# A change to a kernel

A Trainium2 kernel in Tile. Each change is traced through the code before it is run; then its result is given, and at the end why.

## The inputs

From the reference program:

~~~python
D_MODEL = 1024
BATCH = 1
SEQ = 128
DEPTH = 2
DEC_BATCH = 1
DEC_SEQ = 512
PAST_LEN = 128
GRID_W = 64
N_EVEN = (DEPTH + 1) // 2
N_ODD = DEPTH // 2
MIX_A = D_MODEL // 2
A_GROUP = 16
A_GROUPS = MIX_A // A_GROUP
S5_N = 64
MIX_B = D_MODEL - MIX_A
NA_HEADS = 8
NA_HD = MIX_B // NA_HEADS
NA_KH = 8
NA_KW = 16
QBLK = 128
DN_HEADS = 8
DN_DK = D_MODEL // DN_HEADS
DN_DV = D_MODEL // DN_HEADS
DN_CONV = 5
DN_CHUNK = 64
D_FF = 4 * D_MODEL
EPS = 1e-6
kernel_name = "hybrid_s5_natten_gdn_diffusion_step"
~~~

The reference program's inputs, by name, type and shape:

~~~text
x_prompt: float32 [1, 128, 1024]
x_sample: float32 [1, 512, 1024]
c: float32 [1, 1024]
cache_na_k: float32 [1, 1, 128, 8, 64]
cache_na_v: float32 [1, 1, 128, 8, 64]
state_s5_re: float32 [1, 1, 2, 32, 64]
state_s5_im: float32 [1, 1, 2, 32, 64]
state_dn: float32 [1, 1, 2, 8, 128, 128]
c_ctx: float32 [1024]
norm_mix_g: float32 [2, 1024]
norm_ff_g: float32 [2, 1024]
w_mod: float32 [2, 1024, 6144]
b_mod: float32 [2, 6144]
w_ff1: float32 [2, 1024, 4096]
w_ff2: float32 [2, 4096, 1024]
w_in_e: float32 [1, 1024, 2048]
w_out_e: float32 [1, 1024, 1024]
s5_lam_re: float32 [1, 2, 32, 64]
s5_lam_im: float32 [1, 2, 32, 64]
s5_log_dt: float32 [1, 2, 32]
s5_b_re: float32 [1, 2, 32, 64, 16]
s5_b_im: float32 [1, 2, 32, 64, 16]
s5_c_re: float32 [1, 2, 32, 16, 64]
s5_c_im: float32 [1, 2, 32, 16, 64]
s5_d: float32 [1, 512]
s5_w_glu: float32 [1, 512, 512]
s5_b_glu: float32 [1, 512]
na_rpb: float32 [1, 8, 15, 31]
w_in_o: float32 [1, 1024, 4128]
dn_conv_w: float32 [1, 5, 3072]
dn_a_log: float32 [1, 2, 8]
dn_dt_bias: float32 [1, 2, 8]
dn_norm_g: float32 [1, 128]
w_out_o: float32 [1, 1024, 1024]
final_norm_g: float32 [1024]
~~~

## The kernel

This version passes the check below. Parts that the changes do not touch are left out, as marked.

~~~python
import contextlib
import math
import numpy as np
import concourse.bacc as bacc
import concourse.bass as bass
import concourse.tile as tile
from concourse import mybir
from concourse.bass_utils import run_bass_kernel_spmd
F32 = mybir.dt.float32
F32R = mybir.dt.float32r
I32 = mybir.dt.int32
AF = mybir.ActivationFunctionType
# ... lines 13 to 16 left out
T = 640
HB = 320
EPS = 1e-6
NEG = -1e30
MAGIC = 12582912.0
HALVES = (slice(0, 320), slice(320, 640))
PARTS = (((slice(0, 128), 0), (slice(128, 320), 1)), ((slice(320, 640), 1),))
def _blk(w):
    k, n = w.shape
    return np.ascontiguousarray(w.reshape(k // 128, 128, n // 128, 128).transpose(2, 1, 0, 3))
def _blk256(w):
    k, n = w.shape
# ... lines 29 to 32 left out
def layout(i):
# ... lines 34 to 61 left out
    cw = np.concatenate(cols)
    ab = np.zeros((1024, 128), f)
    for n, s in enumerate((4096, 4104, 4112, 4120)):
        ab[:, 32 * n:32 * n + 8] = wo[:, s:s + 8]
    o["wino"] = np.concatenate([_blk(ab), _blk(wo[:, cw]), _blk(wo[:, 3072:4096])], 0)
    o["wouto"] = _blk(i["w_out_o"][0])
    o["convw"] = np.ascontiguousarray(i["dn_conv_w"][0][:, cw].reshape(5, 24, 128).transpose(2, 1, 0))
# ... lines 69 to 92 left out
    dd = np.zeros((4, 32, 4, 2), f)
    dd[:, :16] = d.transpose(2, 3, 0, 1)
    o["s5d"] = np.ascontiguousarray(dd.reshape(128, 8))
# ... lines 96 to 99 left out
    bias = np.full((8, 3, 128, 256), NEG, f)
    for kind, (c0, k0) in enumerate(((0, 0), (16, 8), (48, 32))):
# ... lines 102 to 107 left out
        bias[:, kind][:, ok] = rpb[:, dr[ok], dc[ok]]
    o["nab"] = np.ascontiguousarray(bias.reshape(4, 2, 3, 128, 256).transpose(0, 3, 2, 1, 4))
    o["ckT"] = np.ascontiguousarray(i["cache_na_k"][0, 0].reshape(128, 4, 128).transpose(2, 1, 0))
    o["cv"] = np.ascontiguousarray(i["cache_na_v"][0, 0].reshape(128, 512))
    cst = np.zeros((128, 128 + 128 + 128 + 16 + 4 + 128), f)
    cst[:, :128] = np.eye(128)
    jj, ii = np.meshgrid(np.arange(128), np.arange(128), indexing="ij")
    cst[:, 128:256] = np.where(jj <= ii, 0, NEG)
    cst[:, 256:384] = np.where(jj >= ii, 0, NEG)
    cst[:, 384:400] = np.tile(np.concatenate([np.eye(16), np.zeros((16, 16))]), (4, 1))
    cst[:64, 400] = -1.0
    cst[64:, 400] = 1.0
    cst[:, 402:404] = 1.0
    cst[:, 404:532] = np.kron(np.eye(4), np.tril(np.ones((32, 32))))
    o["cst"] = cst
# ... lines 123 to 125 left out
class Build:
    def __init__(self, tc, A, O, dbg=None):
        self.tc, self.nc, self.A, self.O, self.dbg = tc, tc.nc, A, O, dbg
    def ap(self, t, offset, ap):
        return bass.AP(tensor=t.tensor, offset=t.offset + offset, ap=[list(x) for x in ap])
    def ps(self, tag):
        return self.psum.tile([128, 512], F32, name=tag, tag=tag, bufs=2)
    def tl(self, shape, tag, dt=F32, bufs=None):
        P = self.PA if tag in ("ct", "rt", "L", "s5tmp") else self.P
        return P.tile(shape, dt, name=tag, tag=tag, bufs=bufs or self.BUFS.get(tag, 1))
# ... lines 136 to 152 left out
    def weight(self, src, kt=8, j=0):
        nc = self.nc
        raw = self.wp.tile([128, 8, 128], F32, name="raw", tag="raw", bufs=2)
        P, th, tl, bufs = (self.wp, "whi", "wlo", 2) if j < 2 else (self.WX, *(self.WT or (f"whix{j}", f"wlox{j}", 1)))
        hi = P.tile([128, 8, 128], F32R, name="whi", tag=th, bufs=bufs)
        lo = P.tile([128, 8, 128], F32R, name="wlo", tag=tl, bufs=bufs)
        nc.sync.dma_start(out=raw[:, :kt], in_=src)
# ... lines 160 to 163 left out
    def mm_step(self, w, rhs, h, k, kt, p, n, c0=0):
# ... lines 165 to 167 left out
        s = slice(c0 + h * n, c0 + h * n + n)
# ... lines 169 to 171 left out
    def gemm(self, srcs, rhs, evac, kt=8, lead=1, tail=1, mid=None, after=None, n=HB, tags=("pg",)):
        M = len(srcs)
# ... lines 174 to 178 left out
        for i, (m, g) in enumerate(groups):
            ws = [self.weight(s, kt, j) for j, s in enumerate(srcs[m:m + g])]
            for h in range(2):
                done = 0
                if i == 0 and h == 0:
                    done = lead
                    ps = [bank() for _ in ws[:lead]]
                    for k in range(kt):
                        for w, p in zip(ws, ps):
                            self.mm_step(w, rhs, h, k, kt, p, n)
                    for j, p in enumerate(ps):
# ... lines 190 to 192 left out
                for j, w in list(enumerate(ws))[done:]:
# ... lines 194 to 202 left out
    def mod_setup(self):
# ... lines 204 to 206 left out
        th = self.cp.tile([128, 8, 2], F32, name="cth")
        nc.scalar.activation(th, ct, AF.Tanh, scale=0.5)
        nc.vector.scalar_tensor_tensor(th, th, 1.0, ct, op0=ALU.add, op1=ALU.mult)
        self.sc = self.cp.tile([128, 8, 32], F32, name="scond")
        nc.vector.memset(self.sc, 0.0)
        nc.vector.tensor_scalar(self.sc[:, :, 0:2], th, 0.5, None, op0=ALU.mult)
# ... lines 213 to 219 left out
    def mod_load(self, l, nb, kh, P, tag=None):
        tag, bufs = (tag, 1) if tag else self.mraw[:2]
# ... lines 222 to 227 left out
    def mod_half(self, l, nb, kh, P, tag="pc", row=None, dst=None):
# ... lines 229 to 238 left out
        if kh == 1:
# ... lines 240 to 250 left out
            nc.vector.tensor_tensor(self.mod[l][:, 2 * nb:2 * nb + 2] if dst is None else dst, tmp,
                                    self.bm[:, l, 2 * nb:2 * nb + 2].unsqueeze(2).to_broadcast([128, 2, 2]),
                                    op=ALU.add)
    def mod_list(self, l, c0, c1):
        return [(l, nb, kh) for nb in range(c0 * 4, c1 * 4) for kh in range(2)]
    def mod_scale(self, l, chunk, ni, name):
        nc = self.nc
        a = self.cp.tile([128, 8, 2], F32, name=name)
        nc.vector.scalar_tensor_tensor(a, self.mod[l][:, chunk * 8:chunk * 8 + 8], 1.0,
                                       self.ng[:, ni].unsqueeze(2).to_broadcast([128, 8, 2]),
# ... lines 261 to 274 left out
    def rstd_bcast(self, st, tag="pc"):
        nc = self.nc
        ps = self.ps(tag)
        tiles = (0, 128, 192)
        for i, t0 in enumerate(tiles):
# ... lines 280 to 284 left out
        for i in (2, 1, 0):
            nc.tensor.transpose(bc[:, tiles[i]:tiles[i] + 128], y[:, i:i + 1].to_broadcast([128, 128]), self.ident)
        return bc
    def norm_step(self, h, k, x, bc, a, sh, dst, first=False):
# ... lines 289 to 291 left out
        for s, cond in PARTS[h]:
            ls = slice(s.start - h * HB, s.stop - h * HB)
            nc.vector.scalar_tensor_tensor(f[:, ls], x[:, s], a[:, cond:cond + 1], bc[:, ls], op0=ALU.mult, op1=ALU.mult)
            b = sh[:, cond:cond + 1]
            nc.scalar.activation(hi[:, s], f[:, ls], AF.Identity, bias=b)
            if (k % 2 == 0):
                nc.vector.scalar_tensor_tensor(lo[:, s], f[:, ls], b, hi[:, s], op0=ALU.add, op1=ALU.subtract)
            else:
                nc.scalar.activation(f[:, ls], f[:, ls], AF.Identity, bias=b)
# ... lines 301 to 308 left out
    def start(self, x, dst, P):
# ... lines 310 to 317 left out
        pairs = [[(0, 4 * n + i, kh) for n in range(2) for kh in range(2)] for i in range(4)]
        for pair in pairs:
# ... lines 320 to 329 left out
        for i, pair in enumerate(pairs):
# ... lines 331 to 335 left out
            nc.vector.scalar_tensor_tensor(md[1], md[1], 1.0, self.ng[:, 0, 2 * i:2 * i + 2].unsqueeze(2).to_broadcast([128, 2, 2]),
                                           op0=ALU.add, op1=ALU.mult)
            for k in (2 * i, 2 * i + 1):
                for h in range(2):
                    self.norm_step(h, k, x[k], bcs[h], md[1][:, k % 2], md[0][:, k % 2], dst[k], True)
                for j, w in enumerate(ws):
# ... lines 342 to 356 left out
    def residual(self, x, l, chunk, m, h, p, st):
        nc = self.nc
        for s, cond in PARTS[h]:
            ls = slice(s.start - h * HB, s.stop - h * HB)
# ... lines 361 to 364 left out
    def quarters(self, hn, pool, tpool):
        nc = self.nc
        V = nc.vector
        AD, SU = ALU.add, ALU.subtract
        Ts = [[tpool.tile([128, 4, HB], F32R, name=f"T{i}{n}") for n in "hl"] for i in range(1, 4)]
        a, b = HALVES
        def split(f, hi, lo):
# ... lines 372 to 381 left out
        for k in range(4):
# ... lines 383 to 391 left out
            split(f, Ts[0][0][:, k], Ts[0][1][:, k])
            f, g = diff(q(B2, b), q(B1, b), True)
            split(f, Ts[2][0][:, k], Ts[2][1][:, k])
            V.tensor_tensor(g, f, B1[0][:, a], op=AD)
            V.tensor_tensor(g, g, B1[1][:, a], op=AD)
            split(g, Ts[1][0][:, k], Ts[1][1][:, k])
            yield Ts
        for k in range(4):
            f = diff((Ts[1][0][:, k], Ts[1][1][:, k]), (hn[4 + k][0][:, a], hn[4 + k][1][:, a]))
            split(f, hn[k][0][:, b], hn[k][1][:, b])
        yield Ts
    def seven(self, srcs, hn, Ts, evac, pool, after):
        nc = self.nc
        V = nc.vector
        AD, SU = ALU.add, ALU.subtract
        a, b = HALVES
        n = len(srcs) // 2
        raws, slots = {}, {}
# ... lines 410 to 421 left out
        def prep(i, j):
# ... lines 423 to 433 left out
            src = (A11, S2, A12, A21, S1, A22, S2)[j]
# ... lines 435 to 437 left out
            nc.scalar.activation(t[:, 0:4], src, AF.Copy)
            (V if j % 2 else nc.gpsimd).tensor_tensor(t[:, 4:8], src, t[:, 0:4], op=SU)
# ... lines 440 to 449 left out
        for o, (i, j) in enumerate(order):
# ... lines 451 to 484 left out
    def mlp(self, l, x, hn, st_next, pool, fillers, norm=None, between=(), last=None, tpool=None):
# ... lines 486 to 493 left out
        for q in range(4):
            def split(m, h, sq):
# ... lines 496 to 498 left out
            def ev1(m, h, p):
# ... lines 500 to 502 left out
                split(m, h, p)
            def ev7(m, h, r, p):
                nc.scalar.activation(r, r, AF.Relu)
                nc.scalar.activation(p, r, AF.Square)
                split(m, h, p)
# ... lines 508 to 533 left out
        for m, t in zip(between[2:], [f"T{i}{n}" for i in range(1, 4) for n in "hl"]):
# ... lines 535 to 541 left out
    def s5_params(self, P, sm, ring):
        nc, A = self.nc, self.A
        V = nc.vector
# ... lines 545 to 563 left out
        M, AD, SU = ALU.mult, ALU.add, ALU.subtract
# ... lines 565 to 581 left out
        for n, pl in enumerate((ring, ring, P, P)):
# ... lines 583 to 585 left out
        sgn = self.cst[:, 400:401]
        dt = exp(prm[:, 2])
        are = tt(prm[:, 0], dt, M)
# ... lines 589 to 624 left out
        bx = lambda a: a.unsqueeze(2).to_broadcast([128, 64, 16])
# ... lines 626 to 633 left out
        V.tensor_tensor(Bb2, bc[1], bx(qr), op=M)
        V.tensor_tensor(tmp, bc[0], bx(qis), op=M)
        V.tensor_tensor(Bb2, Bb2, tmp, op=SU)
        V.tensor_scalar(Bb2, Bb2, sgn, None, op0=M)
        nc.gpsimd.tensor_scalar(bc[2], bc[2], sgn, -1.0, op0=M, op1=M)
        self.Bb1, self.Bb2, self.C1, self.C2 = Bb1, Bb2, bc[2], bc[3]
        pr, pi = (P.tile([128, T], F32, name=n)[:, :576].rearrange("p (a b) -> p a b", b=9) for n in ("pwr", "pwi"))
        wk = ring.tile([128, 4, 32, 4], F32, name="pw", tag="mraw", bufs=16)
        w1, w2 = wk[:, 0], wk[:, 1]
        for d in range(2):
            ps = slice(32 * d, 32 * d + 32)
            def rg(a, b):
                return slice(a, b + 1) if d == 0 else slice(8 - b, 8 - a + 1)
# ... lines 647 to 650 left out
            V.tensor_copy(w(pr, 1, 1), lbr[:, ps].unsqueeze(2))
            V.tensor_copy(w(pi, 1, 1), lbi[:, ps].unsqueeze(2))
            for n in (1, 2, 4):
                xr, xi = w(pr, 1, n), w(pi, 1, n)
                yr = w(pr, n, n).to_broadcast([128, 32, n])
                yi = w(pi, n, n).to_broadcast([128, 32, n])
# ... lines 657 to 663 left out
        self.pr, self.pi = pr, pi
# ... lines 665 to 677 left out
        for d in range(2):
            for n, a in enumerate((c8, s8)):
                nc.gpsimd.tensor_copy(e[64 * d:64 * d + 64, n, :, 1:2], a[64 * d:64 * d + 64, 32 * d:32 * d + 32].unsqueeze(2))
        self.turns(e[:, 0], e[:, 1], 1, 8, wk[:, 2], wk[:, 3], nc.gpsimd)
    def s5_unit(self, b, d, P, U, tb):
        nc = self.nc
        V = nc.vector
        G = nc.gpsimd
        M, AD, SU = ALU.mult, ALU.add, ALU.subtract
        p0 = d * 32 + b * 8
        ps = slice(p0, p0 + 8)
        bc4 = lambda a, ax, sh: a.unsqueeze(ax).to_broadcast(sh)
        sh = [128, 8, 8, 16]
        ks = slice(0, 8) if d == 0 else slice(1, 9)
# ... lines 692 to 709 left out
        V.tensor_tensor(ct, ct, t2, op=SU)
# ... lines 711 to 722 left out
        V.tensor_copy(W[:, :, ex:ex + 1], self.s5x0[:, ps].unsqueeze(2))
# ... lines 724 to 729 left out
        sgn = self.cst[:, 400:401]
        def swap(src, name):
            o = self.tl([128, 8, 82], "s5g")
            nc.sync.dma_start(out=o[0:64], in_=src[64:128])
            nc.sync.dma_start(out=o[64:128], in_=src[0:64])
            return o
        def rotate(src, op, out):
            sw = swap(src, "sw")
            m = self.tl([128, 8, 82], "s5g")
            for so, c_, s_, w_, m_ in zip(segs(src), tab(tb[:, 0]), tab(tb[:, 1]), segs(sw), segs(m)):
# ... lines 740 to 745 left out
        nc.scalar.activation(d0, self.s5rho[:, ps].unsqueeze(2).to_broadcast([128, 8, 82]), AF.Copy)
# ... lines 747 to 758 left out
        V.tensor_copy(self.s5fin[:, p0:p0 + 8].unsqueeze(2), Sv[:, :, fin:fin + 1])
        return ct, S
    def turns(self, c, s, n0, n1, w1, w2, eng):
        M, AD, SU = ALU.mult, ALU.add, ALU.subtract
        n = n0
        while n < n1:
            xr, xi = c[:, :, 1:n + 1], s[:, :, 1:n + 1]
            yr = c[:, :, n:n + 1].to_broadcast(list(xr.shape))
            yi = s[:, :, n:n + 1].to_broadcast(list(xr.shape))
# ... lines 768 to 799 left out
    def s5_taps(self, b, P, ct):
        nc = self.nc
        V = nc.vector
        kk = P.tile([128, 2, 15, 16], F32, name="kk")
        pk = []
        for d in range(2):
            p = self.ps("pb")
            pk.append(p[:, :256].rearrange("p (r k q) -> p r k q", r=2, q=16))
            ks = slice(0, 8) if d == 0 else slice(1, 9)
# ... lines 809 to 817 left out
        for r in range(2):
            V.scalar_tensor_tensor(kk[:, r, 7], self.cst[:, 384:400], self.s5d[:, 2 * b + r:2 * b + r + 1],
# ... lines 820 to 830 left out
    def s5_back(self, b, P, U, ct, S, L):
        nc = self.nc
        V = nc.vector
# ... lines 834 to 858 left out
        V.tensor_scalar(q2, q2, 0.044715, 1.0, op0=ALU.mult, op1=ALU.add)
        V.tensor_tensor(q2, q2, y, op=ALU.mult)
        nc.scalar.activation(q2, q2, AF.Tanh, scale=math.sqrt(2.0 / math.pi))
        z = self.tl([128, 656], "s5o")
        V.scalar_tensor_tensor(z, q2, 1.0, y, op0=ALU.add, op1=ALU.mult)
# ... lines 864 to 866 left out
    def attention(self, hp, qkv, ab, P):
        nc = self.nc
        V = nc.vector
# ... lines 870 to 875 left out
        for hh in range(2):
# ... lines 877 to 882 left out
        def block(qs, keys, vts, kind):
# ... lines 884 to 887 left out
            pl = self.ps("pa")
            pc = self.ps("pc") if kind is not None else None
            out = [pl, pc]
            for hh in range(2):
                for p, (kt, k0, w) in zip(out, keys):
# ... lines 893 to 896 left out
            else:
                V.tensor_tensor(S[:, :, :256], two(pl, 256), biases[kind], op=ALU.add)
                nc.scalar.activation(S[:, :, 256:n], two(pc, 128), AF.Copy)
            V.tensor_reduce(ss[:, :, 0:1], S[:, :, :n], axis=AX.X, op=ALU.max)
            V.tensor_scalar(ss[:, :, 1:2], ss[:, :, 0:1], -1.0, None, op0=ALU.mult)
            for hh in range(2):
                nc.scalar.activation(S[:, hh, :n], S[:, hh, :n], AF.Exp, bias=ss[:, hh, 1:2],
# ... lines 904 to 917 left out
            po = self.ps("pc")
            for hh in range(2):
                for i, v in enumerate(vts):
# ... lines 921 to 931 left out
        yield block(slice(0, 128), [(kT, 0, 128)], [vt[:, 0]], None)
        cv = self.cvt[:, hp * 128:hp * 128 + 128]
        for b, (k0, va, vb, kind) in enumerate(((0, 1, 2, 0), (64, 5, 6, 1), (192, 6, 7, 1), (256, 3, 4, 2))):
            yield block(slice(128 + 128 * b, 256 + 128 * b), [(kT, 128 + k0, 256), (self.ckT[:, hp], 0, 128)],
                  [vt[:, va], vt[:, vb], cv], kind)
    def proj_u(self):
# ... lines 938 to 940 left out
        def ev_u(m, h, p):
# ... lines 942 to 946 left out
            c0, c1, lo = (0, 24, 128) if h == 0 else (24, 64, 0)
            nc.scalar.activation(us[m][:, :, c0:c1].rearrange("p j c -> p c j"),
# ... lines 949 to 954 left out
    def even_s5(self, hn, P, fillers):
        nc, A, tc = self.nc, self.A, self.tc
        V = nc.vector
# ... lines 958 to 963 left out
        nc.sync.dma_start(out=self.cvt, in_=A["cv"])
        qkv = [[None] * 3 for _ in range(4)]
        tmp = {}
        def ev(n, h, p):
# ... lines 968 to 974 left out
            for o, i in jobs:
                nc.scalar.activation(o, i, AF.Copy, scale=0.125 if m == 1 else 1.0)
            if h == 1 and m == 0:
                p = self.ps("pc")
# ... lines 979 to 982 left out
            if h == 1 and m == 2:
                offs = [0, 128, 256, 384, 512, 192, 320, 448]
                vt = self.tl([128, 8, 128], "vts")
                for r in range(2):
                    p = self.ps("pc")
# ... lines 988 to 1006 left out
        held = None
        Us = [self.s5_load(t) for t in ust[:2]]
        for b in range(5):
# ... lines 1010 to 1015 left out
            if held:
                with tc.high_priority(offset=-1000):
                    zs.append(self.s5_back(b - 1, P, *held))
            held = (*cur, self.s5_pull(kd)) if cur else None
# ... lines 1020 to 1025 left out
        with tc.high_priority(offset=-500):
            project()
        return zs, qkv
    def even_gate(self, zds, P):
        nc, A = self.nc, self.A
        V = nc.vector
        bglu = self.cp.tile([128, 4], F32, name="bglu")
        nc.sync.dma_start(out=bglu, in_=A["bglu"])
        V.tensor_scalar(bglu, bglu, 0.5, None, op0=ALU.mult)
# ... lines 1035 to 1048 left out
        def ev_g(m, h, p):
# ... lines 1050 to 1053 left out
            nc.scalar.activation(sg, p, AF.Tanh, scale=0.25, bias=bglu[:, m:m + 1])
            V.scalar_tensor_tensor(sg, sg, 1.0, zm[m][:, h * 328:h * 328 + 328], op0=ALU.add, op1=ALU.mult)
            sv = sg.rearrange("p (j c) -> p j c", c=82)
            for o, n, c0 in ((0, 16, 65), (128, 64, 0)):
                hi, lo = (t[:, o:o + 8 * n].rearrange("p (c j) -> p j c", j=8)[:, 4 * h:4 * h + 4] for t in ab[m])
                nc.scalar.activation(hi, sv[:, :, c0:c0 + n], AF.Copy, scale=0.25)
# ... lines 1060 to 1062 left out
    def gates(self, P):
        nc, A = self.nc, self.A
        V = nc.vector
        M, AD, SU = ALU.mult, ALU.add, ALU.subtract
# ... lines 1067 to 1073 left out
        def ev(m, h, p):
            s = HALVES[h]
            nc.scalar.activation(x[:64, s], p[:64], AF.Identity, bias=gpar[:64, 0:1])
            nc.scalar.activation(GB[64:128, s], p[64:128], AF.Tanh, scale=0.5)
# ... lines 1078 to 1081 left out
        nc.scalar.activation(nea, gpar[:64, 1:2], AF.Exp)
        V.tensor_scalar(nea, nea, -1.0, None, op0=M)
        nc.scalar.activation(e[:64], x[:64], AF.Abs)
        nc.scalar.activation(e[:64], e[:64], AF.Exp, scale=-1.0)
        nc.scalar.activation(e[:64], e[:64], AF.Ln, bias=1.0)
# ... lines 1087 to 1093 left out
        V.memset(G2, 0.0)
        for d in range(2):
            r = slice(32 * d, 32 * d + 8)
            g = GB[r].rearrange("p (c t) -> p c t", t=128)
            l = 127 if d == 0 else 0
            V.tensor_tensor(G2[r].rearrange("p (c t) -> p c t", t=128), g[:, :, l:l + 1].to_broadcast([8, 5, 128]), g, op=SU)
        self.gbd = self.dp.tile([32, T], F32, name="gbd")
        for n in range(4):
            nc.sync.dma_start(out=self.ap(self.gbd, 2 * n * T, [[8 * T, 4], [T, 2], [1, T]]), in_=GB[32 * n:32 * n + 8])
        self.dump("gb", GB)
        self.col = self.P.tile([128, 5, 4, 8], F32, name="gcol")
        self.kds = self.P.tile([128, 5, 2, 8], F32, name="gkd")
        self.ngc = self.P.tile([128, 5, 2, 8], F32, name="ngc")
        self.neg = self.P.tile([128, 5, 2, 8], F32, name="gneg")
        for src, dst, n in ((GB, self.col, 4), (G2, self.kds, 2)):
            for c0, c1 in ((0, 4), (4, 5)):
                p = self.ps("pc")
                for c in range(c0, c1):
                    nc.tensor.transpose(p[:, 128 * (c - c0):128 * (c - c0) + 128], src[:, 128 * c:128 * c + 128], self.ident)
                v = p.rearrange("p (c k h) -> p c k h", c=4, h=32)[:, :c1 - c0, :n, :8]
                V.tensor_copy(dst[:, c0:c1], v)
        V.tensor_scalar(self.ngc, self.col[:, :, 0:2], -1.0, None, op0=M)
        nc.scalar.activation(self.neg, self.col[:, :, 0:2], AF.Exp)
        V.tensor_scalar(self.neg, self.neg, -1.0, None, op0=M)
        nc.scalar.activation(self.kds, self.kds, AF.Exp)
        yield
    def gdn_project(self, pr, hn, P, first=None, mid=None):
        nc, A = self.nc, self.A
        V = nc.vector
        M, AD, SU = ALU.mult, ALU.add, ALU.subtract
        out = {}
        cb = {}
        rq = self.sp.tile([128, 5, 2], F32, name="rq", tag="rq", bufs=2)
        pd = dict(pd=self.dp.tile([128, 5, 8, 128], F32, name=f"pd{pr}"))
        def keep(kind, hh, src):
            nc.sync.dma_start(out=pd["pd"][:, :, 2 * kind + hh], in_=src)
        ktok = [self.tl([128, 5, 128], "ktok") for hh in range(2)]
        vtok = [self.tl([128, 5, 128], "vtok") for hh in range(2)]
        def squares(ty):
            p = self.ps("pc")
            for hh in range(2):
                for c0, c1 in ((0, 3), (3, 5)):
                    sq = P.tile([128, 4, 128], F32, name="tsq", bufs=1)
                    nc.scalar.activation(sq[:, :c1 - c0].rearrange("p a b -> p (a b)"),
                                         out[2 * ty + hh][:, 128 * c0:128 * c1], AF.Square)
                    for c in range(c0, c1):
                        i = 2 * c + hh
                        nc.tensor.matmul(p[:, 2 * i:2 * i + 2], sq[:, c - c0], self.ones2, start=True, stop=True)
            ssq = self.sp.tile([128, 10], F32, name="ssq", tag="ssq", bufs=2)
            V.tensor_scalar(ssq, p[:, 0:20:2], EPS, None, op0=AD)
            return self.rsqrt(self.sp, ssq, 10, "l2n").rearrange("p (c h) -> p c h", h=2)
        def normalize(rk):
            for hh in range(2):
                nc.vector.tensor_tensor(ktok[hh], ktok[hh], rk[:, :, hh:hh + 1].to_broadcast([128, 5, 128]), op=M)
                keep(2, hh, ktok[hh])
            khT = [self.tl([128, 5, 128], "khT") for hh in range(2)]
            for part in range(3):
                p = self.ps("pc")
                jobs = [(c, part) for c in range(1, 5)] if part < 2 else [(0, 0), (0, 1)]
                for i, (c, hh) in enumerate(jobs):
                    nc.tensor.transpose(p[:, 128 * i:128 * i + 128], ktok[hh][:, c], self.ident)
                if part < 2:
                    nc.scalar.activation(khT[part][:, 1:5].rearrange("p a b -> p (a b)"), p, AF.Copy)
                else:
                    for hh in range(2):
                        V.tensor_copy(khT[hh][:, 0], p[:, 128 * hh:128 * hh + 128])
            for hh in range(2):
                keep(0, hh, khT[hh])
            pd["kT"] = khT
        def tok(ty):
            for part in range(3):
                p = self.ps("pc")
                jobs = [(c, part) for c in range(1, 5)] if part < 2 else [(0, 0), (0, 1)]
                for i, (c, hh) in enumerate(jobs):
                    nc.tensor.transpose(p[:, 128 * i:128 * i + 128], out[2 * ty + hh][:, 128 * c:128 * c + 128], self.ident)
                n = len(jobs)
                pv = p.rearrange("p (a b) -> p a b", a=4)[:, :n]
                dst = ktok if ty == 0 else vtok
                if part < 2:
                    nc.scalar.activation(dst[part][:, 1:5], pv, AF.Copy)
                else:
                    for hh in range(2):
                        V.tensor_copy(dst[hh][:, 0], pv[:, hh])
        def ev(m, h, p):
            if h == 0:
                cb[m] = self.tl([128, 646], "cb")
                for a in (0, 130, 644):
                    nc.gpsimd.memset(cb[m][:, a:a + 2], 0.0)
                nc.scalar.activation(cb[m][:, 2:130], p[:, :128], AF.Copy)
                nc.scalar.activation(cb[m][:, 132:324], p[:, 128:320], AF.Copy)
                return
# ... lines 1185 to 1207 stand in the diff
                tok(0)
                normalize(rk)
            if m == 3:
                V.tensor_scalar(rq, squares(1), 128.0 ** -0.5, None, op0=M)
            if m == 5:
                tok(2)
            if mid:
                mid(m, pd)
            if m in (2, 3):
                keep(1, m - 2, cv[:, 0:T].rearrange("p (c t) -> p c t", c=5))
            if m == 5:
                for hh in range(2):
                    keep(3, hh, vtok[hh])
        w = [A["wino"][1 + 6 * pr + m] for m in range(6)]
        if first:
            first, ev0 = first
            def evac(m, h, p):
                if m:
                    ev(m - 1, h, p)
                else:
                    ev0(m, h, p)
                    if h:
                        next(first)
            self.WX, self.WT = P, ("gTT", "gTT", 2)
            self.gemm([A["wino"][0]] + w, hn, evac, lead=2, tags=("pg", "pa"))
            self.WT = None
        else:
            self.gemm(w, hn, ev, lead=1)
        pd["rq"] = rq
        return pd
    def decay(self, bc, c, pr):
        nc = self.nc
        m = self.cst[:, 128:384].rearrange("p (d b) -> p d b", d=2).unsqueeze(2).to_broadcast([128, 2, 2, 128])
        v = bc.rearrange("p (d h) b -> p d h b", d=2)
        nc.gpsimd.tensor_tensor(v, v, m, op=ALU.add)
        for u in range(4):
            d, hh = divmod(u, 2)
            nc.scalar.activation(bc[:, u], bc[:, u], AF.Exp, bias=self.ngc[:, c, d, 2 * pr + hh:2 * pr + hh + 1])
    US = 4 * (32 * 128 + 32)
    def gdn_group(self, pr, c, pd, P, ub, ud, ed):
        nc = self.nc
        V = nc.vector
        E = P.tile([128, 4, 128], F32, name="gbg", bufs=2)
        nc.sync.dma_start(out=E, in_=self.ap(self.gbd, 8 * pr * T + c * 128, [[0, 128], [T, 4], [1, 128]]))
        bt = P.tile([128, 4, 128], F32, name="gbb", bufs=1)
        nc.sync.dma_start(out=bt, in_=self.ap(self.gbd, (8 * pr + 4) * T + c * 128, [[0, 128], [T, 4], [1, 128]]))
        self.decay(E, c, pr)
        nc.sync.dma_start(out=ed[:, c], in_=E)
        pk = self.ps("pb")
        for hh in range(2):
            nc.tensor.matmul(pk[:, hh * 128:hh * 128 + 128], pd["kT"][hh][:, c], pd["kT"][hh][:, c],
                             start=True, stop=True)
        pv = pk[:, :256].rearrange("p (h b) -> p h b", h=2)
        uf = P.tile([128, 4, 128], F32, name="gau", bufs=2)
        v4 = lambda t: t.rearrange("p (d h) b -> p d h b", d=2)
        V.tensor_tensor(v4(uf), pv.unsqueeze(1).to_broadcast([128, 2, 2, 128]), v4(E), op=ALU.mult)
        nc.gpsimd.tensor_tensor(uf, uf, bt, op=ALU.mult)
        o = c * 2 * self.US
        for d in range(2):
            nc.sync.dma_start(out=self.ap(ud, o + 10 * d * self.US, [[128, 128], [self.US, 2], [1, 128]]),
                              in_=uf[:, 2 * d:2 * d + 2])
        ut = P.tile([128, 2, 128], F32, name="gut", bufs=1)
        V.transpose(ut.rearrange("p a b -> p (a b)"), uf[:, 2:4].rearrange("p a b -> p (a b)"))
        utd = self.dp.tile([2 * self.US], F32, name=f"utd_{pr}_{c}", tag="utd", bufs=10)
        nc.sync.dma_start(out=self.ap(utd, 0, [[128, 128], [self.US, 2], [1, 128]]), in_=ut)
        for d, src, o in ((0, ud, o), (1, utd, 0)):
            nc.sync.dma_start(out=ub[16 * c + 8 * d:16 * c + 8 * d + 8],
                              in_=self.ap(src, o, [[self.US // 4, 8], [128, 32], [1, 32]]))
    def gdn_blocks(self, pr, ub, P):
        nc = self.nc
        V = nc.vector
        D = ub
        V.memset(D.rearrange("p a b -> p (a b)")[:, 0:1024:33], 1.0)
        tmp = P.tile([80, 256], F32, name="sbt", bufs=1)
        for j in range(31):
            n, m = 31 - j, j + 1
            t = tmp[:, :n * m].rearrange("p (a b) -> p a b", b=m)
            V.tensor_tensor(t, ub[:, j, j + 1:32].unsqueeze(2).to_broadcast([80, n, m]),
                            D[:, j, 0:m].unsqueeze(1).to_broadcast([80, n, m]), op=ALU.mult)
            V.tensor_tensor(D[:, j + 1:32, 0:m], D[:, j + 1:32, 0:m], t, op=ALU.subtract)
            if j < 30:
                tmp = P.tile([80, 256], F32, name="sbt", bufs=1)
        dd = self.dp.tile([20, 4, 1024], F32, name="dd", tag="dd", bufs=2)
        nc.sync.dma_start(out=dd.rearrange("a b c -> (a b) c"), in_=D.rearrange("p a b -> p (a b)"))
        return dd
# ... lines 1293 to 1313 stand in the diff
        def bank(n):
            return self.ps("pb")[:, :320].rearrange("p (c h j) -> p c h j", c=5, h=2)
        p = bank(0)
        for c, hh in CH:
            for a in (0, 64):
                x, y = slice(a, a + 32), slice(a + 32, a + 64)
                mm(p[y, c, hh], uo[:, 0, c, hh, a:a + 32], D[:, c, hh, x], a + 32)
                mm(p[x, c, hh], uo[:, 1, c, hh, a:a + 32], D[:, c, 2 + hh, y], a)
        X = cm[:, :10].rearrange("p (c h) j -> p c h j", c=5)
        ACT.activation(X, p, AF.Copy)
        pD, pT = bank(0), bank(0)
        for c, hh in CH:
            mm(pD[32:64, c, hh], TT[:, c, hh, 32:64], X[:, c, hh], 32)
            mm(pD[64:96, c, hh], TT[:, c, 2 + hh, 64:96], X[:, c, hh], 64)
        ACT.activation(D[32:64, :, 0:2, 0:32], pD[32:64], AF.Copy, scale=-1.0)
        ACT.activation(D[64:96, :, 2:4, 96:128], pD[64:96], AF.Copy, scale=-1.0)
        for c, hh in CH:
            for a in (0, 64):
                x, y = slice(a, a + 32), slice(a + 32, a + 64)
                mm(pT[x, c, hh], X[:, c, hh], TT[:, c, hh, y], a)
                mm(pT[y, c, hh], X[:, c, hh], TT[:, c, 2 + hh, x], a + 32)
        for a in (0, 64):
            x, y = slice(a, a + 32), slice(a + 32, a + 64)
            ACT.activation(TT[x, :, 0:2, y], pT[x], AF.Copy, scale=-1.0)
            ACT.activation(TT[y, :, 2:4, x], pT[y], AF.Copy, scale=-1.0)
        x, y = slice(0, 64), slice(64, 128)
        Y = cm.rearrange("p (c h a) j -> p c h (a j)", c=5, h=2)
        parts = ((0, 4), (4, 5))
        for c0, c1 in parts:
            p = self.ps("pb").rearrange("p (c h j) -> p c h j", c=4, h=2)
            for c in range(c0, c1):
                for hh in range(2):
                    mm(p[y, c - c0, hh], uo[:, 0, c, hh, 32:96], D[:, c, hh, x], 64)
                    mm(p[x, c - c0, hh], uo[:, 1, c, hh, 0:64], D[:, c, 2 + hh, y], 0)
            ACT.activation(Y[:, c0:c1], p[:, :c1 - c0], AF.Copy)
        for c0, c1 in parts:
            p = self.ps("pb").rearrange("p (c h j) -> p c h j", c=4, h=2)
            for c in range(c0, c1):
                for hh in range(2):
                    mm(p[x, c - c0, hh], Y[:, c, hh], TT[:, c, hh, y], 0)
                    mm(p[y, c - c0, hh], Y[:, c, hh], TT[:, c, 2 + hh, x], 64)
            ACT.activation(TT[x, c0:c1, 0:2, y], p[x, :c1 - c0], AF.Copy, scale=-1.0)
            ACT.activation(TT[y, c0:c1, 2:4, x], p[y, :c1 - c0], AF.Copy, scale=-1.0)
        for c in range(5):
            bt = self.col[:, c, 2:4, 2 * pr:2 * pr + 2]
            if c % 2:
                for u in range(4):
                    ACT.activation(TT[:, c, u], TT[:, c, u], AF.Identity, scale=bt[:, u // 2, u % 2:u % 2 + 1])
            else:
                v = TT[:, c].rearrange("p (d h) b -> p d h b", d=2)
                V.tensor_tensor(v, v, bt.unsqueeze(3).to_broadcast([128, 2, 2, 128]), op=ALU.mult)
        return TT
    CHAIN = dict(otok=("otok", 2), cka=("cka", 3), ckb=("ckb", 3), cbc=("cbc", 2), cgq=("cgq", 2), ckd=("ckd", 2),
                 cR=("cR", 1), cS=("cS", 2))
    LATE = dict(otok=("ktok", 2), cka=("cv", 3), ckb=("khT", 2), cbc=("gbg", 2), cgq=("vtok", 2), ckd=("gau", 2),
                cR=("tsq", 1), cS=("cb", 2))
    def gdn_chain(self, pr, pd, TT, P, roles, bank):
        nc = self.nc
        V = nc.vector
        M, AD, SU = ALU.mult, ALU.add, ALU.subtract
        def ct(shape, role):
            tag, bufs = roles[role]
            return P.tile(shape, F32, name=role, tag=tag, bufs=bufs)
# ... lines 1377 to 1389 stand in the diff
            if t == 4:
                held.clear()
            lds = [load(c) for c in cu]
            bc = ct([128, 4, 128], "cbc")
            for d in range(2):
                nc.sync.dma_start(out=bc[:, 2 * d:2 * d + 2], in_=pd["ed"][:, cu[2 * d], 2 * d:2 * d + 2])
            gq = gl = None
            if t:
                gq = ct([128, 4, 128], "cgq")
                for d in range(2):
# ... lines 1400 to 1411 stand in the diff
                                 start=True, stop=True)
            V.tensor_tensor(bc, p.rearrange("p (a b) -> p a b", a=4), bc, op=M)
            return cu, lds, bc, gq, gl, kdec(cu, lds) if t < 4 else None
        def kdec(cu, lds):
            k = ct([128, 4, 128], "ckd")
            for u in range(4):
                d, hh = divmod(u, 2)
                nc.scalar.activation(k[:, u], lds[u][4 + hh], AF.Identity,
                                     scale=self.kds[:, cu[u], d, 2 * pr + hh:2 * pr + hh + 1])
            return k
        nxt = prep(0)
        cu, lds, ac, gq, gl, kd = nxt
        nxt = prep(1)
        p = psum()
        for u in range(4):
            nc.tensor.matmul(p[:, 128 * u:128 * u + 128], TT[:, cu[u], u], lds[u][6 + u % 2], start=True, stop=True)
        vn = ct([128, 4, 128], "cR")
        nc.scalar.activation(vn.rearrange("p a b -> p (a b)"), p, AF.Copy)
        po, pS = psum(), psum()
        for hh in range(2):
            for d in range(2):
                u = 2 * d + hh
                nc.tensor.matmul(po[:, 128 * hh:128 * hh + 128], vn[:, u], ac[:, u], start=(d == 0), stop=(d == 1))
        for u in range(4):
            nc.tensor.matmul(pS[:, 128 * u:128 * u + 128], kd[:, u], vn[:, u], start=True, stop=True)
        for hh in range(2):
            V.tensor_copy(otok[hh][:, 0], po[:, 128 * hh:128 * hh + 128])
        so = ct([128, 4, 128], "cS")
        nc.scalar.activation(so.rearrange("p a b -> p (a b)"), pS, AF.Copy)
        for d in range(2):
            nc.sync.dma_start(out=self.O["sd"][0, 0, d, 2 * pr:2 * pr + 2].rearrange("h k v -> k h v"),
                              in_=so[:, 2 * d:2 * d + 2])
        S = ct([128, 4, 128], "cS")
        nc.sync.dma_start(out=S, in_=self.A["sdn"][pr].rearrange("k d h v -> k (d h) v"))
        for t in range(1, 5):
            cu, lds, ac, gq, gl, kd = nxt
            if t < 4:
                nxt = prep(t + 1)
            prr = psum()
            for u in range(4):
                nc.tensor.matmul(prr[:, 128 * u:128 * u + 128], lds[u][u % 2], S[:, u],
                                 start=True, stop=True)
            R = ct([128, 4, 128], "cR")
            for u in range(4):
                d, hh = divmod(u, 2)
                V.scalar_tensor_tensor(R[:, u], prr[:, 128 * u:128 * u + 128],
                                       self.neg[:, cu[u], d, 2 * pr + hh:2 * pr + hh + 1],
                                       lds[u][6 + hh], op0=M, op1=AD)
            p = psum()
            for u in range(4):
                nc.tensor.matmul(p[:, 128 * u:128 * u + 128], TT[:, cu[u], u], R[:, u], start=True, stop=True)
            vn = R
            nc.scalar.activation(vn.rearrange("p a b -> p (a b)"), p, AF.Copy)
            po = psum()
            for u in range(4):
                o = po[:, 128 * u:128 * u + 128]
                nc.tensor.matmul(o, S[:, u], gq[:, u], start=True, stop=False)
                nc.tensor.matmul(o, vn[:, u], ac[:, u], start=False, stop=True)
            for u in range(4):
                src = po[:, 128 * u:128 * u + 128]
                dst = otok[u % 2][:, cu[u]]
                if t <= 2:
                    nc.scalar.activation(dst, src, AF.Copy)
                else:
                    V.tensor_tensor(dst, src, dst, op=AD)
            if t < 4:
                pS = psum()
                for u in range(4):
                    nc.tensor.matmul(pS[:, 128 * u:128 * u + 128], kd[:, u], vn[:, u], start=True, stop=True)
                Sn = ct([128, 4, 128], "cS")
                for u in range(4):
                    V.scalar_tensor_tensor(Sn[:, u], S[:, u], gl[:, u:u + 1], pS[:, 128 * u:128 * u + 128],
                                           op0=M, op1=AD)
                S = Sn
        od = self.dp.tile([2, 128, T], F32, name=f"od{pr}")
        p = psum()
        for hh in range(2):
            nc.sync.dma_start(out=od[hh], in_=otok[hh].rearrange("p c j -> p (c j)"))
            sq = self.tl([128, 5, 128], "osq")
            nc.scalar.activation(sq, otok[hh], AF.Square)
# ... lines 1492 to 1495 left out
        rq = pd["rq"].rearrange("p a b -> p (a b)")
        V.tensor_tensor(sm, p[:, 0:20:2], rq, op=M)
        V.tensor_tensor(sm, sm, rq, op=M)
# ... lines 1499 to 1501 left out
        V.tensor_tensor(sc, r, rq, op=M)
# ... lines 1503 to 1523 left out
    def normed(self, hh, sc, ot, hi, lo):
        nc = self.nc
        V = nc.vector
        for c0, c1 in ((0, 3), (3, 5)):
            p = self.ps("pb" if hh else "pc")
            for c in range(c0, c1):
                i = 2 * c + hh
                nc.tensor.transpose(p[:, 128 * (c - c0):128 * (c - c0) + 128],
                                    sc[:, i:i + 1].to_broadcast([128, 128]), self.ident)
            s = slice(128 * c0, 128 * c1)
            V.tensor_tensor(ot[:, s], ot[:, s], p[:, :128 * (c1 - c0)], op=ALU.mult)
            nc.scalar.activation(hi[:, s], ot[:, s], AF.Copy)
            V.tensor_tensor(lo[:, s], ot[:, s], hi[:, s], op=ALU.subtract)
    def odd(self, hn, P, fillers, xd):
        nc, A, tc = self.nc, self.A, self.tc
        V = nc.vector
        first = self.gates(P)
        first = first, next(first)
        self.cw = self.P.tile([128, 24, 5], F32, name="cw")
        nc.sync.dma_start(out=self.cw, in_=A["convw"])
        V.tensor_scalar(self.cw, self.cw, 0.5, None, op0=ALU.mult)
        dngh = self.cp.tile([128, 1], F32, name="dngh")
        V.tensor_scalar(dngh, self.dng, 0.5, None, op0=ALU.mult)
        zds = [self.dp.tile([128, T], F32, name=f"zod{m}") for m in range(8)]
        def ev(m, h, p):
            s = HALVES[h]
            th = self.tl([128, HB], "cb")
            nc.scalar.activation(th, p, AF.Tanh, scale=0.5)
            V.scalar_tensor_tensor(th, th, 1.0, p, op0=ALU.add, op1=ALU.mult)
            nc.scalar.activation(th, th, AF.Copy, scale=dngh)
            nc.sync.dma_start(out=zds[m][:, s], in_=th)
# ... lines 1555 to 1568 left out
        def rest(pr, pd, gr, dd, late=False):
            TT = self.gdn_inverse(pr, gr, dd, P)
            ods.append(self.gdn_chain(pr, pd, TT, P, *((self.LATE, "pb") if late else (self.CHAIN, "pa"))))
# ... lines 1572 to 1580 left out
        held = None
        for pr in range(4):
# ... lines 1583 to 1591 left out
            if held:
                solve(*held)
            held = pr, pd, steps[0]
        with tc.high_priority(offset=2000):
            solve(*held)
        with tc.high_priority(offset=0):
# ... lines 1598 to 1606 left out
        for m in range(4):
            o = ot[:, m] if m < 3 else P.tile([128, T], F32, name="gcm")
# ... lines 1609 to 1620 left out
    def odd_out(self, oz, og, sc, x, st, P, go, mods):
        nc, A = self.nc, self.A
        V = nc.vector
        self.WX = P
        for hh in range(2):
# ... lines 1626 to 1629 left out
        for m, t in zip(mods, [f"w{n}x{i}" for i in range(2, 6) for n in ("hi", "lo")]):
# ... lines 1631 to 1633 left out
    def last(self, x, w2, hid, P):
        nc = self.nc
        V = nc.vector
# ... lines 1637 to 1639 left out
        ws = [self.weight(w, 8, j) for j, w in enumerate(w2)]
        for c0, n in ((0, 384), (384, 256)):
            nt = n // 128
            pt = [[self.ps(tag) for _ in range(2)] for tag in ("pa", "pb", "pc")[:nt]]
            sq = P.tile([128, 3, 8], F32, name="fsq", bufs=2)
            for m in range(8):
# ... lines 1646 to 1648 left out
                for s, cond in ((slice(0, 128), 0), (slice(128, 384), 1)) if c0 == 0 else ((slice(384, 640), 1),):
# ... lines 1650 to 1657 left out
            V.tensor_reduce(a[:, :nt].unsqueeze(2), sq[:, :nt], axis=AX.X, op=ALU.add)
            V.tensor_scalar(a[:, :nt], a[:, :nt], 1.0 / 1024, EPS, op0=ALU.mult, op1=ALU.add)
            r = self.rsqrt(P, a[:, :nt], nt, f"f{nt}")
            for t in range(nt):
                tt = c0 // 128 + t
                dst = self.O["ys"][0, 128 * tt - 128:128 * tt] if tt else self.O["yp"][0]
                for hf in range(2):
                    cs = slice(512 * hf, 512 * hf + 512)
                    o = P.tile([128, 512], F32, name="yo", bufs=4)
                    if t == nt - 1 and hf:
                        nc.scalar.activation(o, pt[t][hf], AF.Copy, scale=r[:, t:t + 1])
# ... lines 1669 to 1672 left out
    BUFS = dict(s5g=6, s5s=6, s5o=3, bp=1, bpt=1, ct=4, rt=2, vts=2,
                cv=3, khT=2, ktok=2, vtok=2, cb=2, otok=2, osq=1)
    def run(self, stop=None):
        nc, A, tc = self.nc, self.A, self.tc
        with contextlib.ExitStack() as es:
# ... lines 1678 to 1683 left out
            self.psum = pool(name="ps", bufs=1, space=PSUM)
            self.cst = self.cp.tile([128, 532], F32, name="cst")
            nc.sync.dma_start(out=self.cst, in_=A["cst"])
            self.ident = self.cst[:, 0:128]
            self.ones2 = self.cst[:, 402:404]
# ... lines 1689 to 1691 left out
            def split(name, pools):
                return [(P.tile([128, T], F32R, name=f"{name}h{k}", tag=f"hh{k}"),
                         P.tile([128, T], F32R, name=f"{name}l{k}", tag=f"hl{k}")) for k, P in enumerate(pools)]
            def norm(x, l, ch, ni, st, second=None):
                pools = [self.hA] * 2 + [second or self.hA] * 6
                dst = split(f"h{l}{ch}", pools)
# ... lines 1698 to 1700 left out
            def load(P, src, name):
                x = [P.tile([128, T], F32, name=f"{name}{k}") for k in range(8)]
                for k in range(8):
                    nc.sync.dma_start(out=x[k], in_=src(k))
# ... lines 1705 to 1707 left out
            with contextlib.ExitStack() as ph:
# ... lines 1709 to 1711 left out
                with phase("n0") as P:
                    x = load(P, lambda k: A["xT"][:, k], "x0")
                    hn = split("h00", [self.hA] * 8)
# ... lines 1715 to 1751 left out
                with phase("oe") as P:
# ... lines 1753 to 1768 left out
                    for m in mods:
                        self.mod_half(*m, P, tag="pc", row=(P, "mrow", 2))
# ... lines 1771 to 1799 left out
def kernel(**inputs):
    arrays = layout(inputs)
    nc = bacc.Bacc("TRN2", target_bir_lowering=False, num_devices=1)
    A = {k: nc.dram_tensor("in_" + k, v.shape, mybir.dt.from_np(v.dtype), kind="ExternalInput").ap()
# ... lines 1804 to 1809 left out
~~~

## The check

Each version is built for the chip and then run in the instruction-level simulator with its race detector on. The run must end, and the outputs must be finite and agree with the reference within bounds. A version can fail by a data race, a semaphore race, a deadlock, NaN or inf, wrong values, a read of memory that it has not written, or a refusal by the build. The simulator fills memory that was never written with NaN and refuses most reads of bytes that still belong to an earlier tile. Tile gives a tile its slot at its first write; tiles of one tag take their slots in the order in which the code first writes them, while other ready work may be reordered; a deadlock over slots is found when the kernel is built.

## Change 1, to the kernel above

~~~diff
--- before.py
+++ after.py
@@ -1185,23 +1185,18 @@
             nc.scalar.activation(cb[m][:, 324:644], p, AF.Copy)
             cw = self.cw[:, 6 * pr + m]
             cv = self.tl([128, 642], "cv")
-            nc.scalar.activation(cv, cb[m][:, 0:642], AF.Identity, scale=cw[:, 0:1])
-            split = m > 3 and pr > 0
-            for t in range(1, 4 if split else 5):
-                V.scalar_tensor_tensor(cv, cb[m][:, t:t + 642], cw[:, t:t + 1], cv, op0=M, op1=AD)
-            if split:
-                cy = cb[m][:, 4:646]
-                nc.scalar.activation(cy, cy, AF.Identity, scale=cw[:, 4:5])
-                nc.gpsimd.tensor_tensor(cv, cv, cy, op=AD)
-            th = cb[m][:, 0:642]
-            nc.scalar.activation(th, cv, AF.Tanh)
-            if m in (2, 3):
-                nc.scalar.activation(th, th, AF.Identity, bias=1.0)
-                nc.gpsimd.tensor_tensor(cv[:, 0:128], th[:, 0:128], cv[:, 0:128], op=M)
-                nc.gpsimd.tensor_tensor(cv[:, 128:T], th[:, 130:642], cv[:, 130:642], op=M)
-            else:
-                V.scalar_tensor_tensor(cv[:, 0:128], th[:, 0:128], 1.0, cv[:, 0:128], op0=AD, op1=M)
-                V.scalar_tensor_tensor(cv[:, 128:T], th[:, 130:642], 1.0, cv[:, 130:642], op0=AD, op1=M)
+            cl = self.ps("pc")
+            parts = ((cv[:, 0:128], 0), (cl, 130))
+            for o, c0 in parts:
+                nc.scalar.activation(o, cb[m][:, c0:c0 + o.shape[1]], AF.Identity, scale=cw[:, 0:1])
+            for t in range(1, 5):
+                for o, c0 in parts[::-1]:
+                    V.scalar_tensor_tensor(o, cb[m][:, c0 + t:c0 + t + o.shape[1]], cw[:, t:t + 1], o, op0=M, op1=AD)
+            th = cb[m]
+            for o, c0 in parts[::-1]:
+                nc.scalar.activation(th[:, c0:c0 + o.shape[1]], o, AF.Tanh)
+            for (o, c0), c1 in zip(parts[::-1], (128, 0)):
+                V.scalar_tensor_tensor(cv[:, c1:c1 + o.shape[1]], th[:, c0:c0 + o.shape[1]], 1.0, o, op0=AD, op1=M)
             out[m] = cv
             if m == 1:
                 rk = squares(0)
@@ -1293,21 +1288,24 @@
     def gdn_inverse(self, pr, ud, dd, P):
         nc = self.nc
         V, G, ACT = nc.vector, nc.gpsimd, nc.scalar
-        cm = P.tile([128, 20, 32], F32, name="gcm")
-        nc.sync.dma_start(out=cm, in_=self.ap(dd, 0, [[32, 128], [4096, 20], [1, 32]]))
         uo = P.tile([128, 2, 5, 2, 96], F32, name="guf")
         for d in range(2):
             nc.sync.dma_start(out=uo[:, d].rearrange("p c h j -> p (c h) j"), in_=self.ap(ud, 10 * d * self.US + 32 - 32 * d,
                                                         [[128, 128], [self.US, 10], [1, 96]]))
-        mask = self.cst[:, 404:532].rearrange("p (b j) -> p b j", b=4).unsqueeze(1).to_broadcast([128, 2, 4, 32])
         D = P.tile([128, 5, 4, 128], F32, name="gD")
         TT = P.tile([128, 5, 4, 128], F32, name="gTT", bufs=2)
+        for d, a in enumerate((D, TT)):
+            G.memset(a[:, :, 2 * d:2 * d + 2], 0.0)
+            for k in range(4):
+                r = slice(32 * k, 32 * k + 32)
+                for hh in range(2):
+                    nc.sync.dma_start(out=a[r, :, 2 * d + hh, r],
+                                      in_=self.ap(dd, 4096 * (2 * d + hh) + 1024 * k, [[32, 32], [16384, 5], [1, 32]]))
         two = lambda t, c, d: t[:, c, 2 * d:2 * d + 2].rearrange("p u j -> p (u j)")
         for c in range(5):
             for d, a, b in ((0, D, TT), (1, TT, D)):
-                src = cm[:, 4 * c + 2 * d:4 * c + 2 * d + 2].unsqueeze(2).to_broadcast([128, 2, 4, 32])
-                G.tensor_tensor(a[:, c, 2 * d:2 * d + 2].rearrange("p u (b j) -> p u b j", b=4), src, mask, op=ALU.mult)
                 V.transpose(two(b, c, d), two(a, c, d))
+        cm = P.tile([128, 20, 32], F32, name="gcm")
         CH = [(c, hh) for c in range(5) for hh in range(2)]
         def mm(out, l, r, col):
             nc.tensor.matmul(out, l, r, start=True, stop=True, tile_position=(0, col))
@@ -1377,13 +1375,14 @@
         otok = [ct([128, 5, 128], "otok") for hh in range(2)]
         def psum():
             return self.ps(bank)
-        held = {}
+        held, pairs = {}, {}
         def load(c):
             if c not in held:
                 a = [ct([128, 4, 128], n) for n in ("cka", "ckb")]
                 for k in range(2):
                     nc.sync.dma_start(out=a[k], in_=pd["pd"][:, c, 4 * k:4 * k + 4])
                 held[c] = [a[k][:, i] for k in range(2) for i in range(4)]
+                pairs[c] = a
             return held[c]
         def prep(t):
             cu = [t, t, 5 - t, 5 - t] if t else [0] * 4
@@ -1400,12 +1399,14 @@
                     nc.sync.dma_start(out=gq[:, 2 * d:2 * d + 2],
                                       in_=self.ap(self.gbd, (8 * pr + 2 * d) * T + cu[2 * d] * 128,
                                                   [[0, 128], [T, 2], [1, 128]]))
-                nc.scalar.activation(gq, gq, AF.Exp)
+                eg = psum()
+                nc.scalar.activation(eg, gq.rearrange("p a b -> p (a b)"), AF.Exp)
+                eg = eg.rearrange("p (a b) -> p a b", a=4)
                 gl = P.tile([128, 4], F32, name="cgl", bufs=4)
-                V.tensor_copy(gl[:, 0:2].unsqueeze(2), gq[:, 0:2, 127:128])
-                V.tensor_copy(gl[:, 2:4].unsqueeze(2), gq[:, 2:4, 0:1])
-                for u in range(4):
-                    nc.gpsimd.tensor_tensor(gq[:, u], gq[:, u], lds[u][2 + u % 2], op=M)
+                V.tensor_copy(gl[:, 0:2].unsqueeze(2), eg[:, 0:2, 127:128])
+                V.tensor_copy(gl[:, 2:4].unsqueeze(2), eg[:, 2:4, 0:1])
+                for d in range(2):
+                    V.tensor_tensor(gq[:, 2 * d:2 * d + 2], eg[:, 2 * d:2 * d + 2], pairs[cu[2 * d]][0][:, 2:4], op=M)
             p = psum()
             for u in range(4):
                 nc.tensor.matmul(p[:, 128 * u:128 * u + 128], lds[u][u % 2], lds[u][2 + u % 2],
~~~

### Trace

1. The diff, hunk by hunk.
 - `ev`: the depthwise convolution over `cb[m]` (646 columns) moves from one 642-wide `cv` to two parts, `cv[:, 0:128]` and a PSUM tile `cl = self.ps("pc")` of 512 fp32. The `split` branch and the gpsimd products go.
 - `gdn_inverse`: the load of `cm` (tag `gcm`), the `mask` view `cst[:, 404:532]` and the `G.tensor_tensor(..., mask, op=ALU.mult)` go. Memsets of half of `D` and half of `TT` come in, with 16 DMAs from `dd`. `cm` is now allocated later, as scratch.
 - `gdn_chain`: `pairs` keeps the whole `cka`/`ckb` tiles.
 - `prep`: exp of `gq` goes into a PSUM tile `eg`, and vector multiplies replace the gpsimd ones.

2. `ev`, indices. Do the two parts cover what the 642-wide form used? Part 0 reads `cb[:, t:t+128]` up to column 131 at t = 4; columns 2:130 are data, and 0:2 and 130:132 are memset. Part 1 reads `cb[:, 130+t:642+t]`, 130:642 at t = 0, 132:644 at t = 2 and 134:646 at t = 4; the last column is 645, inside 646, and 644:646 is memset. Old outputs 0:128 and 130:642 are the ones that were kept, so nothing needed is lost. Columns 128:130 of the old `cv` were discarded.

3. `ev`, in-place use. `th = cb[m]` is overwritten by each tanh only after the taps that read the same columns, and Tile orders those accesses. The last loop pairs `(cl, 130)` with c1 = 128 and `(cv[:, 0:128], 0)` with c1 = 0. It writes `cv[:, 128:640]` from `th[:, 130:642]` and `cl`, then `cv[:, 0:128]` from `th[:, 0:128]`. Columns 640:642 of `cv` stay unwritten; the printed readers take `0:T` or 128-column blocks up to 640, so they are never touched.

4. `ev`, legality. Each `V.scalar_tensor_tensor` on `cl` takes `cb` or `th` from SBUF and `cl` from PSUM, one PSUM tensor input. The Trainium skill's PSUM page allows at most one of these on VectorE and 4-byte writes from VectorE and ScalarE. `cl` is 2048 bytes, exactly one bank. For m in (2, 3) the sum and product are the same formula as before.

5. `ev`, slots. `pc` has 2 banks. For m = 1, `cl` is first written, then `p` in `squares(0)`, then three in `tok(0)`. `cl` is last read by the product into `cv[:, 128:640]`, which needs `th`, `cl` and the slot of `cv`, so it likely frees before anything later in `pc` must have it. No cycle shows in these lines. Some of the callers' fillers that use `pc` are left out.

6. `gdn_inverse`, addresses. Old `cm[p, n, j]` was `dd` at 32p + 4096n + j, with n = 4c + 2d + hh. New: `4096 * (2 * d + hh) + 1024 * k` with `[[32, 32], [16384, 5], [1, 32]]`. For d = 0, hh = 0, k = 0, c = 0 it starts at 0; for d = 1, hh = 0, k = 2, c = 2 it starts at 8192 + 2048 + 32768 = 43008, which is n = 10, block 2; for the last, d = 1, hh = 1, k = 3, c = 4, it starts at 12288 + 3072 + 65536 = 80896, which is n = 19, block 3. Its last element is 81919, the end of 20 * 4 * 1024. The destination `a[r, :, 2 * d + hh, r]` is [32, 5, 32], with partitions in dim 0. Placement is right.

7. `gdn_inverse`, coverage and scratch. `G.memset` covers D[:, :, 0:2] and TT[:, :, 2:4]; the transposes fill TT[:, :, 0:2] and D[:, :, 2:4]. `cm` is first written by `ACT.activation(X, p, AF.Copy)` on `cm[:, :10]`, which `X` covers exactly; `Y` is written in parts 0:4 and 4:5 before its reads. No unwritten read results.

8. `gdn_inverse`, contents. Did the mask do more than place blocks? It was `np.kron(np.eye(4), np.tril(np.ones((32, 32))))`: within each block, row i keeps only columns 0..i. The new DMAs copy all 32 columns. What sits above the diagonal in `dd`? `gdn_blocks` sets `D = ub`, the same buffer, and sets the diagonal to 1. At j = 0 it reads `ub[:, 0, 1:32]` and writes `D[:, 1:32, 0:1]`; at j = 15 it reads row 15, columns 16:32, and writes rows 16:32, columns 0:16; at j = 30 it reads one entry, column 31, and writes row 31, columns 0:31. Every write is strictly below the diagonal. The strictly upper entries, the original U used as multipliers, are never cleared, and `dd` receives the whole of `D`.

9. Are those upper entries zero? For d = 0, the decay mask `np.where(jj <= ii, 0, NEG)` keeps column >= row, so `uf` is nonzero exactly in the upper triangle and near zero below. For d = 1 it keeps the lower triangle and `V.transpose` into `ut` makes it upper. The block address step `self.US // 4` = 4128 = 32 * 128 + 32 picks diagonal blocks. The entries are key dot product, times decay, times beta: ordinary data, and they must be nonzero for the inversion to do anything.

10. Consequence. For d = 0, D's diagonal blocks are now inverse plus strictly upper U, and TT's are its transpose; for d = 1 the two are swapped. The following matmuls use whole blocks, such as `D[:, c, hh, x]` and `TT[:, c, hh, 32:64]`, and copy back only off-diagonal blocks. The returned TT carries the extra entries into `TT[:, cu[u], u]` for every chunk, so later tokens leak into earlier ones. No printed line masks them afterwards. Values stay finite: U holds bounded products and no division follows from it.

11. `prep` and `pairs`. `pairs[cu[2 * d]][0][:, 2:4]` equals `lds[u][2 + u % 2]` for hh = 0, 1. At t = 1 cu is [1, 1, 4, 4]; at t = 3, [3, 3, 2, 2], held from t = 2; at t = 4, `held.clear()` forces new loads and both entries of `pairs` are replaced. `eg` is a full bank, read by four vector instructions, each with one PSUM input. Before prep(1) nothing in the chain's bank is kept; `eg` and `p` both drain inside prep, and `po`, `pS` come later. That closes slot order.

12. Weighing. The missing triangle mask is certain on every schedule and alters both the `sd` state and the odd layer's output. The other hunks trace clean. The bounds are not printed, yet U is of the order of the inverse's own off-diagonal terms, so a miss is expected. The forecast is finite but wrong values.

Verdict before the run: it gives wrong values (chance of passing: 4 in 100).

### Result

The version deadlocked.

~~~text
DeadlockException: Deadlock detected!
Tile gTT_14213 (needed by I-14223, InstMemset from kernel.py::1298) is waiting for a slot of tag 'gTT' (without tag= or offset=, a tile's tag is its name) of pool 'l1' (bufs=2); all of that tag's slots are held by gTT_11433, gTT_12823.
Tile cgq_11785 (needed by I-11786, InstDMACopy from kernel.py::1399) is waiting for a slot of tag 'cgq' (without tag= or offset=, a tile's tag is its name) of pool 'l1' (bufs=2); all of that tag's slots are held by cgq_11665, cgq_11722.
Tile cka_11715 (needed by I-11717, InstDMACopy from kernel.py::1383) is waiting for a slot of tag 'cka' (without tag= or offset=, a tile's tag is its name) of pool 'l1' (bufs=3); all of that tag's slots are held by cka_11654, cka_11658, cka_11711.
Tile ckb_11716 (needed by I-11718, InstDMACopy from kernel.py::1383) is waiting for a slot of tag 'ckb' (without tag= or offset=, a tile's tag is its name) of pool 'l1' (bufs=3); all of that tag's slots are held by ckb_11655, ckb_11659, ckb_11712.
Tile cbc_11782 (needed by I-11783, InstDMACopy from kernel.py::1394) is waiting for a slot of tag 'cbc' (without tag= or offset=, a tile's tag is its name) of pool 'l1' (bufs=2); all of that tag's slots are held by cbc_11662, cbc_11719.
Tile ckd_11801 (needed by I-11804, InstActivation from kernel.py::1420) is waiting for a slot of tag 'ckd' (without tag= or offset=, a tile's tag is its name) of pool 'l1' (bufs=2); all of that tag's slots are held by ckd_11681, ckd_11738.
Tile pa_11743 (needed by I-11744, InstMatmult from kernel.py::1453) is waiting for a slot of tag 'pa' (without tag= or offset=, a tile's tag is its name) of pool 'ps' (bufs=2); all of that tag's slots are held by pa_11725, pa_11732.
Tile rq_11984 (needed by I-12448, InstTensorScalarPtr from kernel.py::1206) is waiting for a slot of tag 'rq' (without tag= or offset=, a tile's tag is its name) of pool 'sp' (bufs=2); all of that tag's slots are held by rq_10594, rq_9746.
[cut]
~~~

## Trying a fix

The message is cut. pa_11743, wanted by line 1453, is prr of t = 1; pa_11725 and pa_11732 are eg and p of prep(2), emitted first. cka_11654, cka_11658 and cka_11711 hold chunks 1, 4 and 2; chunk 3, cka_11715, waits. eg's second multiply and p's matmuls for u = 2, 3 need chunk 3, but chunks 1 and 4 free only after prr. The added eg = psum() took the bank that prr used: a cycle, contrary to step 11. Prep(4) repeats it. A repair must emit prr before the next prep; moving prep after R keeps eg and serves both banks' tags. The gTT, cgq and rq lines are likely followers. Steps 8 to 10 named a second fault: the uncleared upper triangle. Clearing each row after its use in gdn_blocks mends it without the mask.

~~~diff
--- before.py
+++ after.py
@@ -1280,4 +1280,5 @@
             V.tensor_tensor(t, ub[:, j, j + 1:32].unsqueeze(2).to_broadcast([80, n, m]),
                             D[:, j, 0:m].unsqueeze(1).to_broadcast([80, n, m]), op=ALU.mult)
+            V.memset(D[:, j, j + 1:32], 0.0)
             V.tensor_tensor(D[:, j + 1:32, 0:m], D[:, j + 1:32, 0:m], t, op=ALU.subtract)
             if j < 30:
@@ -1447,6 +1448,4 @@
         for t in range(1, 5):
             cu, lds, ac, gq, gl, kd = nxt
-            if t < 4:
-                nxt = prep(t + 1)
             prr = psum()
             for u in range(4):
@@ -1459,4 +1458,6 @@
                                        self.neg[:, cu[u], d, 2 * pr + hh:2 * pr + hh + 1],
                                        lds[u][6 + hh], op0=M, op1=AD)
+            if t < 4:
+                nxt = prep(t + 1)
             p = psum()
             for u in range(4):
~~~

After R, both old cka chunks and the prr bank are free on work already emitted, so eg and p can drain in both roles, and no tile is added. The 31 small memsets clear row j only after its sole read, so dd holds the unit lower inverse. The remaining risk is pc pressure from cl among left-out fillers, and another slot cycle hidden by the cut message; a pass is likely. Chance of passing: 84 in 100.

The patched version passed the check.

The run confirms that both edits together pass the check (the patched version was not run on a chip); no run tested either edit alone, so the need for the `V.memset` rests on the code. The order cures the cycle and keeps `eg` in PSUM. It gives up emitting the next prep ahead of `prr` and `R`. "A repair must emit prr before the next prep" is false: keeping the exponential in `gq` would also free the bank.

## Why change 1 failed

The rule comes from the check's text and the message: a tile waits until a slot of its tag is free, so a prefetch closes a cycle when its tiles hold every bank of a tag, the code after it needs one of those banks, and none of them can drain until that code has freed another slot. Before the change `prep` held one bank, that of `p`, while a load waited; the other was left for `prr`. That free bank protected these lines.

On a chip. The build stops while the instructions are being ordered, so no program exists and nothing reaches a chip.

The trace in hindsight. Step 11 went wrong: "`eg` and `p` both drain inside prep". It assumed that the operands of the draining instructions were available. It noted that t = 3 reuses the tiles of t = 2 and that the t = 4 loads are new, but it did not count live tiles against `cka=("cka", 3)` and banks against `bufs=2`. Those printed lines give the cycle.

Steps 8 to 10 found a separate fault that the build never reached. The reading holds in the code; its effect on the outputs was not run. The patched version clears the entries above the diagonal in `gdn_blocks`, so it does not have that fault and needs no `mask`. Step 12's "The other hunks trace clean" is false, and its ranking put wrong values ahead of a build-time cycle.

To carry over. When a change adds a PSUM tile to a prefetch step placed before the current step's matmuls, count the banks that step holds while one of its loads waits for a slot that those later matmuls must free. A tile drains only once every SBUF or PSUM tile that its writers and readers use has a slot.
